# A change to a kernel

A Trainium2 kernel in Tile for eight cores. Each change is traced through the code before it is run; then its result is given, and at the end why.

## The inputs

From the reference program:

~~~python
D_MODEL = 1024
BATCH = 1
SEQ = 1024
DEPTH = 1
N_META = 16
BLOCK = 128
PAD = BLOCK - N_META
WINDOW = 128
A_HEADS = 8
A_KV_HEADS = 2
A_HEAD_DIM = 64
B_HEADS = 8
B_HEAD_DIM = 64
B_Q_RANK = 256
B_KV_RANK = 128
IDX_HEADS = 4
IDX_DIM = 64
TOPK_MAX = 256
N_BUCKETS = 32
MAX_DISTANCE = 128
TOTAL_HEADS = A_HEADS + B_HEADS
D_FF = -(-8 * D_MODEL // (3 * 256)) * 256
EPS = 1e-6
NEG = -1e30
IN_WIDTHS = (A_HEADS * A_HEAD_DIM, A_KV_HEADS * A_HEAD_DIM, A_KV_HEADS * A_HEAD_DIM,
             B_Q_RANK, B_KV_RANK, IDX_HEADS * IDX_DIM, IDX_DIM, IDX_HEADS, 2 * D_MODEL)
IN_SPLITS = tuple(sum(IN_WIDTHS[:i + 1]) for i in range(len(IN_WIDTHS) - 1))
D_IN = sum(IN_WIDTHS)
kernel_name = "hybrid_gated_swa_sink_dsa_mla_block"
_drawn_inputs = setup_float32
def setup_float32(seed: int = 0) -> dict:
    key = jax.random.key(0)
    ks = jax.random.split(key, 24)
    f32 = jnp.float32
    def dense(k, shape, fan_in):
        return jax.random.normal(k, shape, f32) * (fan_in ** -0.5)
    def gain(k, shape):
        return 1.0 + 0.05 * jax.random.normal(k, shape, f32)
    return {
        "x": jax.random.normal(ks[0], (BATCH, SEQ, D_MODEL), f32),
        "meta_tokens": jax.random.normal(ks[1], (N_META, D_MODEL), f32),
        "attn_norm_g": gain(ks[2], (DEPTH, D_MODEL)),
        "w_in": dense(ks[3], (DEPTH, D_MODEL, D_IN), D_MODEL),
        "b_gates": 0.02 * jax.random.normal(ks[4], (DEPTH, 2 * D_MODEL), f32),
        "q_norm_g": gain(ks[5], (DEPTH, B_Q_RANK)),
        "kv_norm_g": gain(ks[6], (DEPTH, B_KV_RANK)),
        "w_uq": dense(ks[7], (DEPTH, B_Q_RANK, B_HEADS * B_HEAD_DIM), B_Q_RANK),
        "w_uk": dense(ks[8], (DEPTH, B_KV_RANK, B_HEADS, B_HEAD_DIM), B_KV_RANK),
        "w_uv": dense(ks[9], (DEPTH, B_KV_RANK, B_HEADS, B_HEAD_DIM), B_KV_RANK),
        "idx_k_ln_g": gain(ks[10], (DEPTH, IDX_DIM)),
        "idx_k_ln_b": 0.02 * jax.random.normal(ks[11], (DEPTH, IDX_DIM), f32),
        "sinks": 0.5 * jax.random.normal(ks[12], (DEPTH, A_HEADS), f32),
        "rel_bias": 0.2 * jax.random.normal(ks[13], (N_BUCKETS, TOTAL_HEADS), f32),
        "w_branch_a": dense(ks[14], (DEPTH, A_HEADS * A_HEAD_DIM, D_MODEL), A_HEADS * A_HEAD_DIM),
        "w_branch_b": dense(ks[15], (DEPTH, B_HEADS * B_HEAD_DIM, D_MODEL), B_HEADS * B_HEAD_DIM),
        "w_out": dense(ks[16], (DEPTH, D_MODEL, D_MODEL), D_MODEL),
        "ffn_norm_g": gain(ks[17], (DEPTH, D_MODEL)),
        "w_ffn_gate": dense(ks[18], (DEPTH, D_MODEL, D_FF), D_MODEL),
        "w_ffn_up": dense(ks[19], (DEPTH, D_MODEL, D_FF), D_MODEL),
        "w_ffn_down": dense(ks[20], (DEPTH, D_FF, D_MODEL), D_FF),
        "final_norm_g": gain(ks[21], (D_MODEL,)),
    }
def setup_float32(seed=0):
    import zlib
    import numpy as np
    out = dict(_drawn_inputs(seed))
    spreads = {}
    factors = {'attn_norm_g': 3.31,
     'b_gates': 8.0,
     'q_norm_g': 8.0,
     'kv_norm_g': 7.14,
     'idx_k_ln_g': 5.895,
     'idx_k_ln_b': 8.0,
     'sinks': 64.0,
     'rel_bias': 2.898,
     'ffn_norm_g': 6.502}
    for name, (base, spread) in spreads.items():
        noise = np.random.default_rng([zlib.crc32(name.encode()), seed]).standard_normal(out[name].shape)
        drawn = base * np.exp(spread * noise) if base else spread * noise
        out[name] = jnp.asarray(drawn.astype(out[name].dtype))
    for name, factor in factors.items():
        out[name] = (out[name] * factor).astype(out[name].dtype)
    return out
def setup_inputs():
    return {k: jnp.asarray(v).astype(jnp.bfloat16) for k, v in setup_float32(0).items()}
~~~

## The kernel

This version passes the check below. Parts that the changes do not touch are left out, as marked.

~~~python
import statistics
import numpy as np
import ml_dtypes
from concourse import bass, mybir
G8 = [list(range(8))]
BF = mybir.dt.bfloat16
F32 = mybir.dt.float32
F32R = mybir.dt.float32r
ACT = mybir.ActivationFunctionType
ALU = mybir.AluOpType
AX = mybir.AxisListType
NEG = -1e30
NW = 15
NGU = 6
NLW = 14
NPT = 2
NWARM = 10
PIECES = ((0, 512), (512, 512))
TOPK = 256
ROUNDS = 14
FULL = 26
EPS = 1e-6
def input_shard_spec():
    return {}
def t5_bucket(d):
    dd = np.maximum(d, 1).astype(np.float32)
    large = 16 + (np.log(dd / np.float32(16)) / np.float32(np.log(8.0)) * 16).astype(np.int32)
    return np.where(d < 16, d, np.minimum(large, 31))
def build_consts():
    bf = ml_dtypes.bfloat16
    c = {}
    c["identb"] = np.eye(128).astype(bf)
    c["identf"] = np.eye(128).astype(np.float32)
    p = np.arange(128)
    rep = np.zeros((128, 8, 128), np.float32)
    for b in range(8):
        for r in range(16):
            rep[b * 16 + r, b, r::16] = NEG
    c["rep"] = rep.astype(bf)
    y = np.arange(1152)
    lim = 128 * (p // 16 + 1) + p % 16
    c["cm"] = np.where(y[None] <= lim[:, None], 0.0, NEG).astype(bf)
    z = np.arange(368)
    oha = np.zeros((128, 4, 368), np.float32)
    ohb = np.zeros((128, 4, 368), np.float32)
    dm = np.zeros((128, 4, 16), np.float32)
    for q in range(128):
        ri, bk = q // 32, q % 32
        for t in range(4):
            d = 4 * t + ri + 240 - z
            bu = t5_bucket(np.maximum(d, 0))
            oha[q, t] = (bu == bk) & (d >= 0) & (d < 128)
            ohb[q, t] = np.where(d >= 0, (bu == bk).astype(np.float32) - (bk == 31), 0)
            dm[q, t, 4 * t + ri] = 1
    hs = np.zeros((128, 2, 4, 128), np.float32)
    for q in range(128):
        for t in range(4):
            for e in range(2):
                hs[q, 0, t, 64 * e:64 * e + 64] = q // 16 == 4 * e + t
                hs[q, 1, t, 64 * e:64 * e + 64] = q // 16 == 2 * t + e
    c["hs"] = hs.astype(bf)
    c["oha"], c["ohb"], c["dm"] = oha.astype(bf), ohb.astype(bf), dm.astype(bf)
    d = (p % 16)[:, None] + 240 - z[None]
    rowc = np.zeros((8, 128, 5 + 2 * ROUNDS), np.float32)
    nd = statistics.NormalDist()
    for core in range(8):
        for q in range(128):
            n = 17 + 128 * (q // 16) + 16 * core + q % 16
            act = n > TOPK
            rowc[core, q, 0] = -nd.inv_cdf(min(TOPK / n, 0.995))
            for i in range(ROUNDS):
                rowc[core, q, 5 + i] = (2.1 if n < 280 else 0.7) * 2.0 ** -i
                rowc[core, q, 5 + ROUNDS + i] = -rowc[core, q, 5 + i] / 2
            rowc[core, q, 2] = act
            rowc[core, q, 3] = 0.0 if act else -1e29
            rowc[core, q, 4] = 0.0 if act else 2048.0
    c["rowc"] = rowc
    c["nega"] = np.where((d >= 0) & (d < 128), 0.0, NEG).astype(bf)
    return c
def kernel(tc, ins, outs):
    nc = tc.nc
    out = outs[0]
    V, S, T, P, SY = nc.vector, nc.scalar, nc.tensor, nc.gpsimd, nc.sync
    cst = {k: nc.inline_tensor(v, name="cst_" + k) for k, v in build_consts().items()}
    sync_dep = mybir.DependencyInfo(mybir.DependencyClass.Sync, mybir.DependencyReason.DATA)
    nosync = mybir.DependencyInfo(mybir.DependencyClass.NoSync, mybir.DependencyReason.DATA)
    def behind(inst, first):
        tc.add_manual_dep(inst.ins, first.ins.name, nosync, reason="engine order")
    def after(load, trig):
        tc.add_manual_dep(load.ins, trig.ins.name, sync_dep, reason="bulk load behind the exchange")
    w_in = ins["w_in"][0].rearrange("(a p) f -> p a f", p=128)
    xv = ins["x"][0].rearrange("(b c r) d -> c b r d", b=8, c=8, r=16)
    with tc.sbuf_pool(name="sb", bufs=1) as pool:
        pguard = [tc.psum_pool(name="psA", bufs=1)]
        pp = [pguard[0].__enter__()]
        nbig, nsm = [2], [4]
        def psum_phase(name, big_bufs, s_bufs):
            pguard[0].__exit__(None, None, None)
            if name is None:
                return
            pguard[0] = tc.psum_pool(name=name, bufs=1, reuse_waits="tile")
            pp[0] = pguard[0].__enter__()
            nbig[0], nsm[0] = big_bufs, s_bufs
# ... lines 104 to 107 left out
        def mk(pl):
            def f(name, shape, dt, **kw):
                return pl.tile(shape, dt, name=name, **kw)
            return f
        keep, sb, sf = mk(pool), mk(pe), mk(p1)
        def ps(shape, dt=F32):
            return pp[0].tile(shape, dt, name="pss", tag="s", bufs=nsm[0])
        def psa(shape, dt=F32):
            return pp[0].tile(shape, dt, name="psa", tag="a", bufs=2)
        def psb(shape, dt=F32):
            return pp[0].tile(shape, dt, name="psbig", tag="big", bufs=nbig[0])
        def wtile():
            return keep("w", [128, 2048], BF, tag="w", bufs=NW)
        wi = keep("wslot", [128, 11808], BF, tag="wslot")[:].rearrange("p (a f) -> p a f", a=8)
        identb = keep("identb", [128, 128], BF)
        identf = keep("identf", [128, 128], F32)
        x_sb = keep("x_sb", [128, 1024], BF)
        veca = sf("veca", [10, 128], BF)
        vec = sf("vec", [27, 128], BF)
        meta = sf("meta", [16, 1024], BF)
        S.dma_start(out=identb[:], in_=cst["identb"][:])
        SY.dma_start(out=veca[0:8], in_=ins["attn_norm_g"][0].rearrange("(a p) -> a p", p=128))
        pid = SY.partition_id()
        S.dma_start(out=wi[:, :, 1408:1476], in_=w_in[:, :, 1408:1476])
        SY.dma_start(out=x_sb[:], in_=xv[bass.ds(pid, 1)][0])
        S.dma_start(out=identf[:], in_=cst["identf"][:])
        S.dma_start(out=wi[:, :, 1152:1408], in_=w_in[:, :, 1152:1408])
        SY.dma_start(out=veca[8:9].rearrange("o (t d) -> o t d", t=2), in_=ins["idx_k_ln_g"][0:1].unsqueeze(1).broadcast_to([1, 2, 64]))
        SY.dma_start(out=veca[9:10].rearrange("o (t d) -> o t d", t=2), in_=ins["idx_k_ln_b"][0:1].unsqueeze(1).broadcast_to([1, 2, 64]))
        SY.dma_start(out=meta[:], in_=ins["meta_tokens"][:, :])
        rowc = sb("rowc", [128, 5 + 2 * ROUNDS], F32)
        SY.dma_start(out=rowc[:], in_=cst["rowc"][bass.ds(pid, 1)][0])
        cmk = sb("cmk", [128, 1040], BF)
        SY.dma_start(out=cmk[:], in_=cst["cm"][:, bass.ds(112 - pid * 16, 1040)])
        SY.dma_start(out=wi[:, :, 768:1152], in_=w_in[:, :, 768:1152])
        SY.dma_start(out=wi[:, :, 512:768], in_=w_in[:, :, 512:768])
        SY.dma_start(out=vec[24:26], in_=ins["q_norm_g"][0].rearrange("(a p) -> a p", p=128))
        SY.dma_start(out=vec[26:27], in_=ins["kv_norm_g"][0].rearrange("(a p) -> a p", p=128))
        SY.dma_start(out=vec[0:8], in_=ins["ffn_norm_g"][0].rearrange("(a p) -> a p", p=128))
        SY.dma_start(out=vec[8:24], in_=ins["b_gates"][0].rearrange("(a p) -> a p", p=128))
# ... lines 148 to 159 left out
        S.activation(out=dact[:], in_=mhalf[:, 0:1], func=ACT.Exp)
# ... lines 161 to 165 left out
        vta = keep("vta", [128, 10], F32)
        V.tensor_copy(vta[:, 0:8], vta_ps[:])
        def rstd_of(alloc, name, ssq, n, rows, k=1):
            ms = alloc(name + "_ms", [rows, k], F32)
            V.tensor_scalar(out=ms[:], in0=ssq, scalar1=1.0 / n, scalar2=EPS, op0=ALU.mult, op1=ALU.add)
            r = alloc(name + "_r", [rows, k], F32)
            P.tensor_tensor(out=r[:], in0=ms[:], in1=mhalf[0:rows, 0:k], op=ALU.pow)
            return r
        xgh = sb("xgh", [128, 8, 144], BF)
        xgl = sb("xgl", [128, 8, 144], BF)
        junka = keep("junka", [128, 1024], BF)
        ssq1 = sf("ssq1", [128, 1], F32)
        S.activation(out=junka[:], in_=x_sb[:], func=ACT.Square, accum_out=ssq1[:])
        tmps = []
        for hf in range(2):
# ... lines 181 to 189 left out
        for hf in range(2):
# ... lines 191 to 194 left out
        V.tensor_copy(vta[:, 8:10], lnp[:, 8:10])
        rs = rstd_of(sb, "rx", ssq1[:], 1024, 128)
        rs2 = sf("rs2", [128, 1], F32)
        V.tensor_tensor(out=rs2[:], in0=rs[:], in1=rs[:], op=ALU.mult)
        def proj(o, c0, n, m0, m, first_after=None):
            k = 0
            for s_ in (xgh, xgl):
                for a in range(8):
                    mm = T.matmul(o, lhsT=s_[:, a, m0:m0 + m], rhs=wi[:, a, c0:c0 + n], start=k == 0, stop=k == 15)
                    if k == 0 and first_after is not None:
                        behind(mm, first_after)
                    k += 1
        def ik_chain(name, pik, r1, r1sq, rows, dst):
            st = sf(name + "_st", [rows, 6], F32)
            V.bn_stats(out=st[:], in_=pik)
            mv = sf(name + "_mv", [rows, 2], F32)
            V.bn_aggr(out=mv[:], in_=st[:])
            t = sf(name + "_t", [rows, 1], F32)
            V.tensor_scalar(out=t[:], in0=mv[:, 1:2], scalar1=r1sq, scalar2=EPS, op0=ALU.mult, op1=ALU.add)
            r = sf(name + "_r", [rows, 1], F32)
            P.tensor_tensor(out=r[:], in0=t[:], in1=mhalf[0:rows, 0:1], op=ALU.pow)
            rr = sf(name + "_rr", [rows, 1], F32)
            V.tensor_tensor(out=rr[:], in0=r[:], in1=r1, op=ALU.mult)
            xc = sf(name + "_xc", [rows, 2, 64], F32)
            V.tensor_scalar(out=xc[:], in0=pik.unsqueeze(1).broadcast_to([rows, 2, 64]), scalar1=mv[:, 0:1], scalar2=rr[:], op0=ALU.subtract, op1=ALU.mult)
            pt = ps([128, rows])
            T.transpose(pt[:], xc[:].rearrange("p t d -> p (t d)"), identf[0:rows, 0:rows])
            S.activation(out=dst[:, 0], in_=pt[:], func=ACT.Identity, scale=vta[:, 8:9], bias=vta[:, 9:10])
            y = sf(name + "_y", [128, rows], F32)
            V.tensor_scalar(out=y[:], in0=pt[:], scalar1=vta[:, 8:9], scalar2=vta[:, 9:10], op0=ALU.mult, op1=ALU.add)
            V.tensor_tensor(out=dst[:, 1], in0=y[:], in1=dst[:, 0], op=ALU.subtract)
        pK = ps([128, 68])
        proj(pK[:], 1408, 68, 0, 128)
        ik_mine = sf("ik_mine", [128, 2, 128], BF)
        ik_chain("ik", pK[:, 0:64], rs[:], rs2[:], 128, ik_mine[:])
        iw = sb("iw", [128, 4], F32)
        V.tensor_scalar(out=iw[:], in0=pK[:, 64:68], scalar1=rs[:], scalar2=None, op0=ALU.mult)
        ik_all = sb("ik_all", [128, 8, 2, 128], BF)
        with tc.collective(replica_groups=G8, shared_outs=[ik_all[:]], sems=1) as cc:
            (r1,) = cc.sems
            inc = cc.remote_dma_broadcast_einops(ik_all[:], ik_mine[:], remote_sem=r1, repeat="R p k f -> S p R k f")
            cc.wait_inc(r1, inc, acquire=[ik_all[:]])
            trig1 = cc.last_trigger
        pI = psb([128, 256])
        proj(pI[:], 1152, 256, 0, 128)
        iqhl = sf("iqhl", [128, 4, 2, 64], BF)
        piq = pI[:].rearrange("p (h d) -> p h d", h=4)
        S.activation(out=iqhl[:, :, 0], in_=piq, func=ACT.Copy, scale=rs[:])
        V.scalar_tensor_tensor(out=iqhl[:, :, 1], in0=piq, scalar=rs[:], in1=iqhl[:, :, 0], op0=ALU.mult, op1=ALU.subtract)
        pt = ps([128, 4, 128], BF)
        for h in range(4):
            T.transpose(pt[:, h], iqhl[:, h].rearrange("p k d -> p (k d)"), identb[:])
        iqT = sb("iqT", [128, 4, 128], BF)
        V.tensor_copy(iqT[:], pt[:])
        tp = ps([128, 8, 16], BF)
        for a in range(8):
            T.transpose(tp[:, a], meta[:, a * 128:(a + 1) * 128], identb[0:16, 0:16])
        mtf = sf("mtf", [128, 8, 16], F32)
        V.tensor_tensor(out=mtf[:], in0=tp[:], in1=vta[:, 0:8].unsqueeze(2).broadcast_to([128, 8, 16]), op=ALU.mult)
        V.tensor_copy(xgh[:, :, 128:144], mtf[:])
        V.tensor_tensor(out=xgl[:, :, 128:144], in0=mtf[:], in1=xgh[:, :, 128:144], op=ALU.subtract)
        ssqm = sf("ssqm", [16, 1], F32)
        S.activation(out=junka[0:16], in_=meta[:], func=ACT.Square, accum_out=ssqm[:])
        rsm = rstd_of(sf, "rm", ssqm[:], 1024, 16)
        rsm2 = sf("rsm2", [16, 1], F32)
        V.tensor_tensor(out=rsm2[:], in0=rsm[:], in1=rsm[:], op=ALU.mult)
        pMk = ps([16, 64])
        proj(pMk[:], 1408, 64, 128, 16)
        ikM = sb("ikM", [128, 2, 16], BF)
        ik_chain("im", pMk[:], rsm[:], rsm2[:], 16, ikM[:])
        def nat(dst):
            return dst.rearrange("p (b c r) -> p b c r", c=8, r=16)
        def gat(src):
            return src.rearrange("p c (b r) -> p b c r", b=8)
        acc = sb("acc", [128, 1040], F32, tag="acc")
        sc = sb("sc", [128, 1040], F32, tag="sc")
        hm = sb("hm", [128, 4], F32)
        hst = sb("hst", [128, 4, 2], F32)
        plm = ps([128, 4, 16])
        for h in range(4):
            for k in range(2):
                T.matmul(plm[:, h], lhsT=iqT[:, h], rhs=ikM[:, k], start=k == 0, stop=k == 1)
        rlm = sb("rlm", [128, 4, 16], F32)
        S.activation(out=rlm[:], in_=plm[:], func=ACT.Relu)
        for h in range(4):
            pl = psb([128, 1024])
            for i in range(2):
                for k in range(2):
                    lastmm = T.matmul(nat(pl[:, 512 * i:512 + 512 * i]), lhsT=iqT[:, h], rhs=gat(ik_all[:, :, k])[:, 4 * i:4 * i + 4], start=k == 0, stop=k == 1)
            rl = sb("rl", [128, 1040], F32, tag="rl", bufs=2)
            S.activation(out=rl[:, 16:1040], in_=pl[:], func=ACT.Relu, accum_out=hm[:, h:h + 1])
            P.tensor_copy(rl[:, 0:16], rlm[:, h])
            P.tensor_tensor(out=hst[:, h, 0:1], in0=hm[:, h:h + 1], in1=iw[:, h:h + 1], op=ALU.mult)
            P.tensor_tensor(out=hst[:, h, 1:2], in0=hst[:, h, 0:1], in1=hst[:, h, 0:1], op=ALU.mult)
            if h:
                P.tensor_tensor(out=hst[:, h], in0=hst[:, h], in1=hst[:, h - 1], op=ALU.add)
            if h == 0:
                V.scalar_tensor_tensor(out=acc[:], in0=rl[:], scalar=iw[:, 0:1], in1=cmk[:], op0=ALU.mult, op1=ALU.add)
            else:
                o = sc if h == 3 else acc
                V.scalar_tensor_tensor(out=o[:], in0=rl[:], scalar=iw[:, h:h + 1], in1=acc[:], op0=ALU.mult, op1=ALU.add)
        vt_ps = ps([128, 27], BF)
        T.transpose(vt_ps[:], vec[:], identb[0:27, 0:27])
        vt = keep("vt", [128, 27], F32)
        V.tensor_copy(vt[:], vt_ps[:])
        xs = sf("xs", [128, 1024], BF)
        V.tensor_scalar(out=xs[:], in0=x_sb[:], scalar1=rs[:], scalar2=None, op0=ALU.mult)
        ms_ = sf("ms_", [16, 1024], BF)
        V.tensor_scalar(out=ms_[:], in0=meta[:], scalar1=rsm[:], scalar2=None, op0=ALU.mult)
        hnT = sb("hnT", [128, 8, 144], BF)
        for hf in range(2):
            tp = ps([128, 4, 144], BF)
            for a in range(4):
                ch = hf * 4 + a
                T.transpose(tp[:, a, 0:128], xs[:, ch * 128:(ch + 1) * 128], identb[:])
                T.transpose(tp[:, a, 128:144], ms_[:, ch * 128:(ch + 1) * 128], identb[0:16, 0:16])
            sl = slice(hf * 4, hf * 4 + 4)
            V.tensor_tensor(out=hnT[:, sl], in0=tp[:], in1=vta[:, sl].unsqueeze(2).broadcast_to([128, 4, 144]), op=ALU.mult)
        pQ = ps([128, 128])
        proj(pQ[:], 1024, 128, 0, 128, lastmm)
        bkv = sf("bkv", [128, 128], F32)
        S.activation(out=bkv[:], in_=pQ[:], func=ACT.Copy, scale=rs[:])
        ssc = sf("ssc", [128, 1], F32)
        S.activation(out=junka[:, 0:128], in_=bkv[:], func=ACT.Square, accum_out=ssc[:])
        def rstd_pool(alloc, name, ssq, n, rows):
            ms = alloc(name + "_ms", [rows, 1], F32)
            P.tensor_scalar(out=ms[:], in0=ssq, scalar1=1.0 / n, scalar2=EPS, op0=ALU.mult, op1=ALU.add)
            r = alloc(name + "_r", [rows, 1], F32)
            P.tensor_tensor(out=r[:], in0=ms[:], in1=mhalf[0:rows, 0:1], op=ALU.pow)
            return r
        rc = rstd_pool(sf, "rc", ssc[:], 128, 128)
        cn = sf("cn", [128, 128], F32)
        P.tensor_scalar(out=cn[:], in0=bkv[:], scalar1=rc[:], scalar2=None, op0=ALU.mult)
        cpk = sf("cpk", [128, 128], F32R)
        pt = ps([128, 128])
        T.transpose(pt[:], cn[:], identf[:])
        S.activation(out=cpk[:], in_=pt[:], func=ACT.Copy, scale=vt[:, 26:27])
        kvpk = sf("kvpk", [128, 2, 128], BF)
        pkv = ps([128, 2, 144])
        for k in range(2):
            for a in range(8):
                mm = T.matmul(pkv[:, k], lhsT=wi[:, a, 512 + 128 * k:640 + 128 * k], rhs=hnT[:, a], start=a == 0, stop=a == 7)
                if a == 0:
                    behind(mm, lastmm)
        S.copy(kvpk[:], pkv[:, :, 0:128])
        c_all = sb("c_all", [128, 8, 128], F32R)
        kv_all = sb("kv_all", [128, 8, 2, 128], BF)
        with tc.collective(replica_groups=G8, shared_outs=[c_all[:], kv_all[:]], sems=2) as cc:
            inc = cc.remote_dma_broadcast_einops(c_all[:], cpk[:], remote_sem=cc.sems[0], repeat="R p f -> S p R f")
            inc = cc.remote_dma_broadcast_einops(kv_all[:], kvpk[:], remote_sem=cc.sems[1], repeat="R p k f -> S p R k f")
# ... lines 345 to 355 left out
        S.activation(out=cm_[:], in_=pMc[:], func=ACT.Copy, scale=rsm[:])
        ssq3 = sf("ssq3", [16, 1], F32)
        S.activation(out=junka[0:16, 0:128], in_=cm_[:], func=ACT.Square, accum_out=ssq3[:])
        r3 = rstd_pool(sf, "rcm", ssq3[:], 128, 16)
        P.tensor_scalar(out=cm_[:], in0=cm_[:], scalar1=r3[:], scalar2=None, op0=ALU.mult)
# ... lines 361 to 364 left out
        S.activation(out=cM[:], in_=pt[:], func=ACT.Copy, scale=vt[:, 26:27])
        S.activation(out=cMb[:], in_=pt[:], func=ACT.Copy, scale=vt[:, 26:27])
        late = []
        def load(q, o, i, trig=None):
            ld = q.dma_start(out=o, in_=i)
            after(ld, trig or trig1)
            return ld
# ... lines 372 to 374 left out
        P.tensor_scalar(out=sd[:], in0=hst[:, 3, 1:2], scalar1=2.14 / 1024 ** 2, scalar2=1e-35, op0=ALU.mult, op1=ALU.add)
        P.tensor_tensor(out=sd[:], in0=sd[:], in1=half[:], op=ALU.pow)
        mean = sb("mean", [128, 1], F32)
        P.tensor_scalar(out=mean[:], in0=hst[:, 3, 0:1], scalar1=1.0 / 1024, scalar2=None, op0=ALU.mult)
        cand = sb("cand", [128, 1], F32)
        V.scalar_tensor_tensor(out=cand[:], in0=sd[:], scalar=rowc[:, 0:1], in1=mean[:], op0=ALU.mult, op1=ALU.add)
        stp = sb("stp", [128, 2, ROUNDS], F32)
        V.tensor_scalar(out=stp[:], in0=rowc[:, 5:5 + 2 * ROUNDS].rearrange("p (t i) -> p t i", t=2), scalar1=sd[:], scalar2=None, op0=ALU.mult)
        cntb = sb("cntb", [128, ROUNDS], F32)
        cnt = cntb[:, 0:1]
        V.tensor_scalar(out=junk[:], in0=sc[:], scalar1=cand[:], scalar2=None, op0=ALU.is_ge, op1=ALU.add, accum_out=cnt)
        base = sb("base0", [128, 1], F32)
        V.tensor_tensor(out=base[:], in0=cand[:], in1=stp[:, 1, 0:1], op=ALU.add)
        d = sb("d0", [128, 1], F32)
        V.scalar_tensor_tensor(out=d[:], in0=cnt, scalar=TOPK - 0.5, in1=stp[:, 0, 0:1], op0=ALU.is_ge, op1=ALU.mult)
# ... lines 390 to 399 left out
        V.tensor_tensor(out=nbase[:], in0=base[:], in1=stp[:, 1, ROUNDS - 1:ROUNDS], op=ALU.subtract)
        V.tensor_tensor(out=hi[:], in0=nbase[:], in1=d[:], op=ALU.add)
# ... lines 402 to 407 left out
        V.scalar_tensor_tensor(out=cntb[:], in0=cntb[:], scalar=TOPK - 0.5, in1=cntb[:], op0=ALU.is_lt, op1=ALU.mult)
        V.tensor_scalar(out=gt[:], in0=sc[:], scalar1=hi[:], scalar2=None, op0=ALU.is_ge)
        V.tensor_reduce(out=chi[:], in_=cntb[:], axis=AX.X, op=ALU.max)
        V.scalar_tensor_tensor(out=acc[:], in0=gt[:], scalar=NEG, in1=sc[:], op0=ALU.mult, op1=ALU.add)
        V.tensor_scalar(out=chi[:], in0=chi[:], scalar1=-1.0, scalar2=float(TOPK), op0=ALU.mult, op1=ALU.add)
        m8 = sb("m8", [128, 8], F32)
        v_max = V.max(out=m8[:], in_=acc[:])
        V.tensor_scalar(out=need[:], in0=chi[:], scalar1=8.0, scalar2=1.0, op0=ALU.min, op1=ALU.max)
        oh8 = sb("oh8", [128, 8], F32)
        thr = sb("thr", [128, 1], F32)
        V.scalar_tensor_tensor(out=oh8[:], in0=i8[:], scalar=need[:], in1=m8[:], op0=ALU.is_equal, op1=ALU.mult, accum_out=thr[:])
        V.scalar_tensor_tensor(out=thr[:], in0=thr[:], scalar=rowc[:, 2:3], in1=rowc[:, 3:4], op0=ALU.mult, op1=ALU.add)
        V.tensor_scalar(out=eq[:], in0=sc[:], scalar1=thr[:], scalar2=None, op0=ALU.is_equal)
        V.tensor_scalar(out=oh8[:], in0=m8[:], scalar1=thr[:], scalar2=None, op0=ALU.is_gt, op1=ALU.add, accum_out=cgt[:])
        V.tensor_tensor_scan(out=acc[:], data0=eq[:], data1=eq[:], initial=0.0, op0=ALU.add, op1=ALU.bypass)
        V.scalar_tensor_tensor(out=need[:], in0=chi[:], scalar=cgt[:], in1=rowc[:, 4:5], op0=ALU.subtract, op1=ALU.add)
        V.tensor_scalar(out=eq[:], in0=acc[:], scalar1=need[:], scalar2=1e-30, op0=ALU.is_gt, op1=ALU.mult)
        unsel = sb("unsel", [128, 1], F32)
        V.scalar_tensor_tensor(out=sel[:], in0=sc[:], scalar=thr[:], in1=eq[:], op0=ALU.subtract, op1=ALU.is_lt, accum_out=unsel[:])
        bad = sb("bad", [128, 1], F32)
        V.tensor_scalar(out=bad[:], in0=unsel[:], scalar1=float(1040 - TOPK), scalar2=rowc[:, 2:3], op0=ALU.not_equal, op1=ALU.mult)
# ... lines 429 to 432 left out
        wuq = sb("wuq", [128, 2, 512], BF)
        load(SY, wuq[:], ins["w_uq"][0].rearrange("(a p) f -> p a f", p=128))
        wuk = sb("wuk", [128, 512], BF)
        load(SY, wuk[:], ins["w_uk"][0].rearrange("c h d -> c (h d)"))
        oha = sb("oha", [128, 4, 256], BF)
        ohb = sb("ohb", [128, 4, 256], BF)
        ngA = sb("ngA", [128, 256], BF)
        load(SY, oha[:], cst["oha"][:, :, bass.ds(112 - pid * 16, 256)])
        load(SY, ohb[:], cst["ohb"][:, :, bass.ds(112 - pid * 16, 256)])
        load(SY, ngA[:], cst["nega"][:, bass.ds(112 - pid * 16, 256)])
        dmt = sb("dmt", [128, 4, 16], BF)
        load(SY, dmt[:], cst["dm"][:])
        rel = sb("rel", [128, 16], BF)
        for i in range(4):
            load(SY, rel[32 * i:32 * i + 32], ins["rel_bias"][:, :])
        sinkb = sb("sinkb", [128, 1], BF)
        for h in range(8):
            load(SY, sinkb[16 * h:16 * h + 16], ins["sinks"][0:1, h:h + 1].broadcast_to([16, 1]))
        hsel = keep("hsel", [128, 2, 4, 128], BF)
        load(SY, hsel[:], cst["hs"][:])
        rep = sb("rep", [128, 8, 128], BF)
        load(SY, rep[:], cst["rep"][:])
        wuv = keep("wuv", [128, 512], BF)
        load(SY, wuv[:], ins["w_uv"][0].rearrange("c h d -> c (h d)"))
        wgts = []
        for q in range(8):
            wgts.append(wtile()[:].rearrange("p (a f) -> p a f", a=8))
            load(SY, wgts[q], w_in[:, :, 1476 + 256 * q:1732 + 256 * q], trig1 if q < 4 else trig2)
        wat = [wtile()[:].rearrange("p (g n) -> p g n", g=2) for _ in range(2)]
        wav = ins["w_branch_a"][0].rearrange("(k g d) n -> k d g n", k=2, g=4)
        for q in range(2):
            for k in range(2):
                load(SY, wat[q][64 * k:64 * k + 64], wav[k][:, 2 * q:2 * q + 2], trig2)
        wbt = [wtile()[:].rearrange("p (g n) -> p g n", g=2) for _ in range(2)]
        wbv = ins["w_branch_b"][0].rearrange("(a p) n -> p a n", p=128)
        for q in range(2):
            load(SY, wbt[q], wbv[:, 2 * q:2 * q + 2], trig2)
        wot = [wtile()[:].rearrange("p (g n) -> p g n", g=2) for _ in range(4)]
        wov = ins["w_out"][0].rearrange("(a p) n -> p a n", p=128)
        for q in range(4):
            load(SY, wot[q], wov[:, 2 * q:2 * q + 2], trig2)
        gfin = keep("gfin", [128, 1024], BF)
        load(SY, gfin[:], ins["final_norm_g"][:].partition_broadcast(128), trig2)
        m16 = keep("m16", [128, 16], F32)
        P.tensor_copy(m16[:], identf[:, 0:16])
        for h in range(1, 8):
            P.tensor_tensor(out=m16[:], in0=m16[:], in1=identf[:, 16 * h:16 * h + 16], op=ALU.add)
        def spread(E_, alloc, name, rd, br, psx):
            hi_ = alloc(name + "_hi", [128, 8, 16], BF)
            lo_ = alloc(name + "_lo", [128, 8, 16], BF)
            f_ = alloc(name + "_f", [128, 8, 16], F32)
            E_.tensor_tensor(out=f_[:], in0=rd.unsqueeze(2).broadcast_to([128, 8, 16]), in1=m16[:].unsqueeze(1).broadcast_to([128, 8, 16]), op=ALU.mult)
            E_.tensor_copy(hi_[:], f_[:])
            E_.tensor_tensor(out=lo_[:], in0=f_[:], in1=hi_[:], op=ALU.subtract)
            pr_ = psx([128, 4, 128])
            for t in range(4):
                for i, x_ in enumerate((hi_, lo_)):
                    T.matmul(pr_[:, t], lhsT=hsel[:, br, t], rhs=x_[:].rearrange("p b r -> p (b r)"), start=i == 0, stop=i == 1)
            r_ = alloc(name + "_R", [128, 4, 128], F32)
            S.copy(r_[:], pr_[:])
            return r_
        pQ = ps([128, 256])
        proj(pQ[:], 768, 256, 0, 128)
        bq = sb("rl", [128, 1040], F32, tag="rl", bufs=2)[:, 0:256]
        S.activation(out=bq, in_=pQ[:], func=ACT.Copy, scale=rs[:])
        ssq = sb("ssq", [128, 1], F32)
        S.activation(out=junka[:, 0:256], in_=bq, func=ACT.Square, accum_out=ssq[:])
        rq = rstd_pool(sb, "rq", ssq[:], 256, 128)
        pt = ps([128, 2, 128])
        for k in range(2):
            qn = st("qn%d" % k, [128, 128], F32)
            S.activation(out=qn[:], in_=bq[:, 128 * k:128 * k + 128], func=ACT.Copy, scale=rq[:])
            T.transpose(pt[:, k], qn[:], identf[:])
        qnT = st("qnT", [128, 2, 128], F32R)
        for k in range(2):
            S.activation(out=qnT[:, k], in_=pt[:, k], func=ACT.Copy, scale=vt[:, 24 + k:25 + k])
        wuqr = st("wuqr", [128, 2, 512], F32R)
        P.tensor_copy(wuqr[:], wuq[:])
# ... lines 511 to 535 left out
        S.activation(out=aqr[:].rearrange("p g k d -> p k g d"), in_=paq[:].rearrange("p (k g d) -> p k g d", k=2, g=4), func=ACT.Copy, scale=0.125)
# ... lines 537 to 543 left out
        LA = st("LA", [128, 2, 4, 8, 16], BF)
# ... lines 545 to 553 left out
        BAB = sb("BAB", [128, 2, 256], BF)
# ... lines 555 to 561 left out
        P.tensor_scalar(out=nsink[:], in0=sinkb[:], scalar1=-1.0, scalar2=None, op0=ALU.mult)
# ... lines 563 to 584 left out
        RA = []
        def branch_scores(qd):
            pa = psa([128, 2, 256])
            for i in range(2):
                b = 2 * qd + i
                T.matmul(pa[:, i], lhsT=identb[:], rhs=(BA1[:] if b == 0 else BAB[:, 0]), start=True, stop=False)
                lw = qpk[:, b].rearrange("p h r -> p (h r)")
                if b == 0:
                    T.matmul(pa[:, i, 112:128], lhsT=lw, rhs=akM[:], start=False, stop=False)
                    T.matmul(nat(pa[:, i, 128:256]), lhsT=lw, rhs=akg[:, 0:1], start=False, stop=True)
                else:
                    T.matmul(nat(pa[:, i]), lhsT=lw, rhs=akg[:, b - 1:b + 1], start=False, stop=True)
            q2 = slice(2 * qd, 2 * qd + 2)
            V.tensor_reduce(out=mxA[:, q2], in_=pa[:], axis=AX.X, op=ALU.max, negate=True)
            V.tensor_scalar(out=negm[:, q2], in0=mxA[:, q2], scalar1=nsink[:], scalar2=None, op0=ALU.min)
            for i in range(2):
                b = 2 * qd + i
                S.activation(out=prA[:, b], in_=pa[:, i], func=ACT.Exp, bias=negm[:, b:b + 1], accum_out=smA[:, b:b + 1])
        def branch_sums():
            es = st("es", [128, 8], F32)
            S.activation(out=es[:], in_=negm[:], func=ACT.Exp, bias=sink[:])
            V.tensor_tensor(out=es[:], in0=es[:], in1=smA[:], op=ALU.add)
            V.reciprocal(out=es[:], in_=es[:])
            RA.append(spread(V, st, "RA", es[:], 0, psa))
        pTs = {}
        def branch_t(hf):
            pt = psa([128, 4, 2, 128], BF)
            for i in range(4):
                for k in range(2):
                    T.transpose(pt[:, i, k], prA[:, 4 * hf + i, 128 * k:128 * k + 128], identb[:])
            tg = ("junk", "eq")[hf]
            pTs[hf] = sb(tg, [128, 1040], BF, tag=tg)[:, 0:1024].rearrange("p (i k n) -> p i k n", i=4, k=2)
            (V.tensor_copy if hf else S.copy)(pTs[hf], pt[:])
        def branch_m(hf):
            po = psa([128, 4, 8, 16])
            for i in range(4):
                b = 4 * hf + i
                for k in range(2):
                    T.matmul(po[:, i].rearrange("p h r -> p (h r)"), lhsT=avR[:, b + k], rhs=pTs[hf][:, i, k], start=k == 0, stop=k == 1)
            for e in range(2):
                sl = slice(64 * e, 64 * e + 64)
                V.tensor_tensor(out=oaT[sl, :, 4 * hf:4 * hf + 4], in0=po[sl, :, 4 * e:4 * e + 4].rearrange("p b g r -> p g b r"),
                                in1=RA[0][sl, :, 64 * hf:64 * hf + 64].rearrange("p g (b r) -> p g b r", b=4), op=ALU.mult)
        gT = keep("gT", [128, 16, 128], BF)
        bgh = sb("bgh", [128, 16], F32)
        P.tensor_scalar(out=bgh[:], in0=vt[:, 8:24], scalar1=0.5, scalar2=None, op0=ALU.mult)
        for t2 in range(4):
            pg = psb([128, 2, 512])
            for i in range(4):
                t = 4 * t2 + i
                for a in range(8):
                    mm = T.matmul(pg[:, i % 2, 128 * (i // 2):128 * (i // 2) + 128], lhsT=wgts[t // 2][:, a, 128 * (t % 2):128 * (t % 2) + 128], rhs=hnT[:, a, 0:128], start=a == 0, stop=a == 7)
                    if t == 8 and a == 0:
                        after(mm, v_max)
                S.activation(out=gT[:, t], in_=pg[:, i % 2, 128 * (i // 2):128 * (i // 2) + 128], func=ACT.Tanh, scale=0.5, bias=bgh[:, t:t + 1])
        taT = keep("taT", [128, 8, 128], BF)
        oaTf = oaT[:].rearrange("p g b r -> p g (b r)")
        def gate_a(hf):
            pA = psa([128, 4, 128])
            for i in range(4):
                dcol = slice(128 * (4 * hf + i), 128 * (4 * hf + i) + 128)
                for k in range(4):
                    T.matmul(pA[:, i], lhsT=wat[k // 2][:, k % 2, dcol], rhs=oaTf[:, k], start=k == 0, stop=k == 3)
            V.scalar_tensor_tensor(out=taT[:, 4 * hf:4 * hf + 4], in0=gT[:, 4 * hf:4 * hf + 4], scalar=1.0, in1=pA[:], op0=ALU.add, op1=ALU.mult)
        gv = ins["w_ffn_gate"][0].rearrange("(a p) n -> p a n", p=128)
        uv = ins["w_ffn_up"][0].rearrange("(a p) n -> p a n", p=128)
        dv = ins["w_ffn_down"][0].rearrange("(a p) n -> p a n", p=128)
        wgu, wdn = [], []
        def gu_load(t, alloc):
            pair = []
            for src in (gv, uv):
                w = alloc()[:].rearrange("p (a f) -> p a f", a=8)
                load(SY, w, src[:, :, 256 * t:256 * t + 256], trig2)
                pair.append(w)
            wgu.append(pair)
        def dn_load(i, w):
            w = w.rearrange("p (a f) -> p a f", a=2)
            load(SY, w, dv[:, 2 * i:2 * i + 2], trig2)
            wdn.append(w)
        gu_load(0, wtile)
        gu_load(1, wtile)
        wsl2 = keep("wslot", [128, 11808], BF, tag="wslot")
        for t in range(2, NGU):
            gu_load(t, wtile)
        psum_flag = ps([1, 1])
        fl = T.matmul(psum_flag[:], lhsT=bad[:], rhs=ones1[:], start=True, stop=True)
        behind(fl, mm)
        flag = sb("flag", [1, 1], mybir.dt.int32)
        V.tensor_copy(flag[:], psum_flag[:])
        rv = V.value_load(flag[0:1, 0:1], min_val=0, max_val=256)
        with tc.If(rv > 0):
            am = sb("am", [128, 1], F32)
            lo = sb("lo", [128, 1], F32)
            st2 = sb("st2", [128, 1], F32)
            V.tensor_scalar(out=acc[:], in0=sc[:], scalar1=-1e29, scalar2=None, op0=ALU.is_gt)
            V.tensor_tensor(out=acc[:], in0=acc[:], in1=sc[:], op=ALU.mult)
            V.tensor_reduce(out=am[:], in_=acc[:], axis=AX.X, op=ALU.max, apply_absolute_value=True)
            V.tensor_scalar(out=lo[:], in0=am[:], scalar1=-1.01, scalar2=-1e-30, op0=ALU.mult, op1=ALU.add)
            for i in range(FULL):
                V.tensor_scalar(out=st2[:], in0=am[:], scalar1=2.03 * 2.0 ** (-i - 1), scalar2=1e-30, op0=ALU.mult, op1=ALU.add)
                V.tensor_tensor(out=cand[:], in0=lo[:], in1=st2[:], op=ALU.add)
                V.tensor_scalar(out=gt[:], in0=sc[:], scalar1=cand[:], scalar2=None, op0=ALU.is_ge, op1=ALU.add, accum_out=cgt[:])
                V.scalar_tensor_tensor(out=cgt[:], in0=cgt[:], scalar=TOPK - 0.5, in1=st2[:], op0=ALU.is_ge, op1=ALU.mult)
                V.tensor_tensor(out=lo[:], in0=lo[:], in1=cgt[:], op=ALU.add)
            V.tensor_tensor(out=hi[:], in0=lo[:], in1=st2[:], op=ALU.add)
            V.tensor_scalar(out=gt[:], in0=sc[:], scalar1=hi[:], scalar2=None, op0=ALU.is_ge, op1=ALU.add, accum_out=cgt[:])
            V.tensor_scalar(out=eq[:], in0=sc[:], scalar1=lo[:], scalar2=None, op0=ALU.is_ge)
            V.tensor_tensor(out=eq[:], in0=eq[:], in1=gt[:], op=ALU.subtract)
            V.tensor_scalar(out=need[:], in0=cgt[:], scalar1=-1.0, scalar2=TOPK + 0.5, op0=ALU.mult, op1=ALU.add)
            V.tensor_tensor_scan(out=acc[:], data0=eq[:], data1=eq[:], initial=0.0, op0=ALU.add, op1=ALU.bypass)
            V.scalar_tensor_tensor(out=eq[:], in0=acc[:], scalar=need[:], in1=eq[:], op0=ALU.is_le, op1=ALU.mult)
            V.tensor_tensor(out=eq[:], in0=eq[:], in1=gt[:], op=ALU.add)
            V.tensor_scalar(out=sel[:], in0=eq[:], scalar1=-1.0, scalar2=1.0, op0=ALU.mult, op1=ALU.add)
        psum_phase("psB", 2, 2)
        latT = keep("latT", [128, 8, 8, 16], BF)
        cg = gat(c_all[:])
        smB = keep("smB", [128, 9], F32)
        FILL = {7: [lambda: branch_scores(0), lambda: branch_scores(1)], 6: [lambda: branch_scores(2)], 5: [lambda: branch_scores(3), lambda: branch_t(0)],
                4: [lambda: branch_t(1)], 3: [branch_sums, lambda: branch_m(0)], 2: [lambda: branch_m(1)], 1: [lambda: gate_a(0)], 0: [lambda: gate_a(1)]}
        for b in range(7, -1, -1):
            nk = 128 * (b + 1)
            pss = psb([128, 1024])
            psm = ps([128, 16]) if b == 7 else pss[:, nk:nk + 16]
            lw = qab[:, b].rearrange("p h r -> p (h r)")
            psm = psm[:] if b == 7 else psm
            early_sel = b < 7
            def mask(o, c, m, first):
                T.matmul(o, lhsT=rep[:, b], rhs=sel[:, c:c + m], start=first, stop=not first)
            for (j, m) in PIECES:
                m = min(m, nk - j)
                if m <= 0:
                    continue
                if early_sel:
                    mask(pss[:, j:j + m], 16 + j, m, True)
                T.matmul(nat(pss[:, j:j + m]), lhsT=lw, rhs=cg[:, j // 128:(j + m) // 128], start=not early_sel, stop=early_sel and j + m <= 128 * (b - 1))
                near = [(i, kb) for i, kb in enumerate((b - 1, b)) if j <= 128 * kb < j + m]
                for i, kb in near:
                    T.matmul(pss[:, 128 * kb:128 * kb + 128], lhsT=identb[:], rhs=BAB[:, 1, 128 * i:128 * i + 128], start=False, stop=early_sel and (i, kb) == near[-1])
            if early_sel:
                mask(psm, 0, 16, True)
            T.matmul(psm, lhsT=lw, rhs=cM[:], start=not early_sel, stop=early_sel and b != 0)
            if b == 0:
                T.matmul(psm, lhsT=identb[:], rhs=BAB[:, 1, 112:128], start=False, stop=True)
            if not early_sel:
                mask(psm, 0, 16, False)
                for (j, m) in PIECES:
                    mask(pss[:, j:j + m], 16 + j, m, False)
            pr = sb("pr", [128, 1152], BF, tag="pr", bufs=2) if b % 2 else sb("rl", [128, 1040], F32, tag="rl", bufs=2)[:].bitcast(BF)[:, 0:1152]
            P.memset(pr[:, nk + 16:nk + 128], 0.0)
            mx = sb("mx", [128, 2], F32, tag="mx", bufs=2)
# ... lines 735 to 744 left out
            if b == 0:
# ... lines 746 to 748 left out
                RB = spread(V, keep, "RB", rdB[:], 1, psa)
# ... lines 750 to 775 left out
        psum_phase("psC", 2, 4)
        def late_w():
            return sl_("lw", [128, 2048], BF, tag="lw", bufs=NLW)
        for t in range(NGU, 11):
# ... lines 780 to 789 left out
        V.tensor_tensor(out=obT[:], in0=po[:], in1=RB[:], op=ALU.mult)
        mxT = sl_("mxT", [128, 8, 128], BF)
        for hf in range(4):
# ... lines 793 to 803 left out
        for hf, (c0, n) in enumerate(((0, 512), (512, 256), (768, 256))):
# ... lines 805 to 813 left out
        pw = psb([128, 512])
        for i in range(NWARM):
            T.matmul(pw[:], lhsT=identb[:], rhs=mxT[:].rearrange("p a n -> p (a n)")[:, 0:512], start=i == 0, stop=i == NWARM - 1)
        V.scalar_tensor_tensor(out=ssh[:, 3:4], in0=ssh[:, 2:3], scalar=1.0 / 1024, in1=ssh[:, 3:4], op0=ALU.mult, op1=ALU.add)
        rh = sl_("rh", [128, 1], F32)
        P.tensor_tensor(out=rh[:], in0=ssh[:, 3:4], in1=mhalf[:, 0:1], op=ALU.pow)
        hsn = sl_("hsn", [128, 1024], BF)
        V.tensor_scalar(out=hsn[:], in0=h_sb[:], scalar1=rh[:], scalar2=None, op0=ALU.mult)
        hn2 = sl_("hn2", [128, 8, 128], BF)
        for hf in range(2):
# ... lines 824 to 872 left out
~~~

## The check

Each version is built for the chip and then run in the instruction-level simulator with its race detector on. The run must end, and the outputs must be finite and agree with the reference within bounds. A version can fail by a data race, a semaphore race, a deadlock, NaN or inf, wrong values, a read of memory that it has not written, or a refusal by the build. The simulator fills memory that was never written with NaN and refuses most reads of bytes that still belong to an earlier tile. Tile gives a tile its slot at its first write; tiles of one tag take their slots in the order in which the code first writes them, while other ready work may be reordered; a deadlock over slots is found when the kernel is built. The race detector takes semaphore waits and drains, with what follows from them, as order. Queue order serves between TensorE's matmuls and transposes, except in the row-tile case below; on another engine it does not order a compute instruction's write after an earlier compute instruction's read, whatever the distance. It also counts as data races, when nothing orders them, two engines on one PSUM bank and 32-partition quadrant, reads included; two matmuls from different row tiles of one tiling mode into one bank and quadrant; and two Pool instructions in which different Q7 cores both read or both write the same 16 partitions, the cores being counted from each operand's start partition. A wait on an engine's compute instruction covers its earlier compute instructions. Most reads of SBUF or PSUM bytes last written under another tensor's name are refused, padding included.

## Change 1, to the kernel above

~~~diff
--- before.py
+++ after.py
@@ -59,6 +59,7 @@
                 hs[q, 0, t, 64 * e:64 * e + 64] = q // 16 == 4 * e + t
                 hs[q, 1, t, 64 * e:64 * e + 64] = q // 16 == 2 * t + e
     c["hs"] = hs.astype(bf)
+    c["m16"] = (p[:, None] % 16 == np.arange(16)[None]).astype(np.float32)
     c["oha"], c["ohb"], c["dm"] = oha.astype(bf), ohb.astype(bf), dm.astype(bf)
     d = (p % 16)[:, None] + 240 - z[None]
     rowc = np.zeros((8, 128, 5 + 2 * ROUNDS), np.float32)
@@ -226,7 +227,8 @@
         pK = ps([128, 68])
         proj(pK[:], 1408, 68, 0, 128)
         ik_mine = sf("ik_mine", [128, 2, 128], BF)
-        ik_chain("ik", pK[:, 0:64], rs[:], rs2[:], 128, ik_mine[:])
+        with tc.high_priority():
+            ik_chain("ik", pK[:, 0:64], rs[:], rs2[:], 128, ik_mine[:])
         iw = sb("iw", [128, 4], F32)
         V.tensor_scalar(out=iw[:], in0=pK[:, 64:68], scalar1=rs[:], scalar2=None, op0=ALU.mult)
         ik_all = sb("ik_all", [128, 8, 2, 128], BF)
@@ -235,6 +237,18 @@
             inc = cc.remote_dma_broadcast_einops(ik_all[:], ik_mine[:], remote_sem=r1, repeat="R p k f -> S p R k f")
             cc.wait_inc(r1, inc, acquire=[ik_all[:]])
             trig1 = cc.last_trigger
+        tp = ps([128, 8, 16], BF)
+        for a in range(8):
+            T.transpose(tp[:, a], meta[:, a * 128:(a + 1) * 128], identb[0:16, 0:16])
+        mtf = sf("mtf", [128, 8, 16], F32)
+        V.tensor_tensor(out=mtf[:], in0=tp[:], in1=vta[:, 0:8].unsqueeze(2).broadcast_to([128, 8, 16]), op=ALU.mult)
+        V.tensor_copy(xgh[:, :, 128:144], mtf[:])
+        V.tensor_tensor(out=xgl[:, :, 128:144], in0=mtf[:], in1=xgh[:, :, 128:144], op=ALU.subtract)
+        ssqm = sf("ssqm", [16, 1], F32)
+        S.activation(out=junka[0:16], in_=meta[:], func=ACT.Square, accum_out=ssqm[:])
+        rsm = rstd_of(sf, "rm", ssqm[:], 1024, 16)
+        rsm2 = sf("rsm2", [16, 1], F32)
+        P.tensor_tensor(out=rsm2[:], in0=rsm[:], in1=rsm[:], op=ALU.mult)
         pI = psb([128, 256])
         proj(pI[:], 1152, 256, 0, 128)
         iqhl = sf("iqhl", [128, 4, 2, 64], BF)
@@ -246,20 +260,11 @@
             T.transpose(pt[:, h], iqhl[:, h].rearrange("p k d -> p (k d)"), identb[:])
         iqT = sb("iqT", [128, 4, 128], BF)
         V.tensor_copy(iqT[:], pt[:])
-        tp = ps([128, 8, 16], BF)
-        for a in range(8):
-            T.transpose(tp[:, a], meta[:, a * 128:(a + 1) * 128], identb[0:16, 0:16])
-        mtf = sf("mtf", [128, 8, 16], F32)
-        V.tensor_tensor(out=mtf[:], in0=tp[:], in1=vta[:, 0:8].unsqueeze(2).broadcast_to([128, 8, 16]), op=ALU.mult)
-        V.tensor_copy(xgh[:, :, 128:144], mtf[:])
-        V.tensor_tensor(out=xgl[:, :, 128:144], in0=mtf[:], in1=xgh[:, :, 128:144], op=ALU.subtract)
-        ssqm = sf("ssqm", [16, 1], F32)
-        S.activation(out=junka[0:16], in_=meta[:], func=ACT.Square, accum_out=ssqm[:])
-        rsm = rstd_of(sf, "rm", ssqm[:], 1024, 16)
-        rsm2 = sf("rsm2", [16, 1], F32)
-        V.tensor_tensor(out=rsm2[:], in0=rsm[:], in1=rsm[:], op=ALU.mult)
         pMk = ps([16, 64])
         proj(pMk[:], 1408, 64, 128, 16)
+        pw = psb([128, 512])
+        for i in range(4):
+            T.matmul(pw[:], lhsT=identb[:], rhs=wi[:, 0, 768:1280], start=i == 0, stop=i == 3)
         ikM = sb("ikM", [128, 2, 16], BF)
         ik_chain("im", pMk[:], rsm[:], rsm2[:], 16, ikM[:])
         def nat(dst):
@@ -270,20 +275,21 @@
         sc = sb("sc", [128, 1040], F32, tag="sc")
         hm = sb("hm", [128, 4], F32)
         hst = sb("hst", [128, 4, 2], F32)
-        plm = ps([128, 4, 16])
-        for h in range(4):
-            for k in range(2):
-                T.matmul(plm[:, h], lhsT=iqT[:, h], rhs=ikM[:, k], start=k == 0, stop=k == 1)
-        rlm = sb("rlm", [128, 4, 16], F32)
-        S.activation(out=rlm[:], in_=plm[:], func=ACT.Relu)
         for h in range(4):
             pl = psb([128, 1024])
             for i in range(2):
                 for k in range(2):
                     lastmm = T.matmul(nat(pl[:, 512 * i:512 + 512 * i]), lhsT=iqT[:, h], rhs=gat(ik_all[:, :, k])[:, 4 * i:4 * i + 4], start=k == 0, stop=k == 1)
+            if h == 0:
+                plm = ps([128, 4, 16])
+                for hh in range(4):
+                    for k in range(2):
+                        mm = T.matmul(plm[:, hh], lhsT=iqT[:, hh], rhs=ikM[:, k], start=k == 0, stop=k == 1)
+                        if hh == 0 and k == 0:
+                            behind(mm, lastmm)
             rl = sb("rl", [128, 1040], F32, tag="rl", bufs=2)
             S.activation(out=rl[:, 16:1040], in_=pl[:], func=ACT.Relu, accum_out=hm[:, h:h + 1])
-            P.tensor_copy(rl[:, 0:16], rlm[:, h])
+            S.activation(out=rl[:, 0:16], in_=plm[:, h], func=ACT.Relu)
             P.tensor_tensor(out=hst[:, h, 0:1], in0=hm[:, h:h + 1], in1=iw[:, h:h + 1], op=ALU.mult)
             P.tensor_tensor(out=hst[:, h, 1:2], in0=hst[:, h, 0:1], in1=hst[:, h, 0:1], op=ALU.mult)
             if h:
@@ -292,24 +298,27 @@
                 V.scalar_tensor_tensor(out=acc[:], in0=rl[:], scalar=iw[:, 0:1], in1=cmk[:], op0=ALU.mult, op1=ALU.add)
             else:
                 o = sc if h == 3 else acc
-                V.scalar_tensor_tensor(out=o[:], in0=rl[:], scalar=iw[:, h:h + 1], in1=acc[:], op0=ALU.mult, op1=ALU.add)
+                last_stt = V.scalar_tensor_tensor(out=o[:], in0=rl[:], scalar=iw[:, h:h + 1], in1=acc[:], op0=ALU.mult, op1=ALU.add)
         vt_ps = ps([128, 27], BF)
         T.transpose(vt_ps[:], vec[:], identb[0:27, 0:27])
         vt = keep("vt", [128, 27], F32)
-        V.tensor_copy(vt[:], vt_ps[:])
+        S.copy(vt[:], vt_ps[:])
         xs = sf("xs", [128, 1024], BF)
-        V.tensor_scalar(out=xs[:], in0=x_sb[:], scalar1=rs[:], scalar2=None, op0=ALU.mult)
+        S.activation(out=xs[:], in_=x_sb[:], func=ACT.Copy, scale=rs[:])
         ms_ = sf("ms_", [16, 1024], BF)
-        V.tensor_scalar(out=ms_[:], in0=meta[:], scalar1=rsm[:], scalar2=None, op0=ALU.mult)
+        S.activation(out=ms_[:], in_=meta[:], func=ACT.Copy, scale=rsm[:])
         hnT = sb("hnT", [128, 8, 144], BF)
         for hf in range(2):
             tp = ps([128, 4, 144], BF)
             for a in range(4):
                 ch = hf * 4 + a
-                T.transpose(tp[:, a, 0:128], xs[:, ch * 128:(ch + 1) * 128], identb[:])
+                hm_ = T.transpose(tp[:, a, 0:128], xs[:, ch * 128:(ch + 1) * 128], identb[:])
+                if ch == 0:
+                    behind(hm_, lastmm)
                 T.transpose(tp[:, a, 128:144], ms_[:, ch * 128:(ch + 1) * 128], identb[0:16, 0:16])
-            sl = slice(hf * 4, hf * 4 + 4)
-            V.tensor_tensor(out=hnT[:, sl], in0=tp[:], in1=vta[:, sl].unsqueeze(2).broadcast_to([128, 4, 144]), op=ALU.mult)
+            for a in range(4):
+                ch = hf * 4 + a
+                S.activation(out=hnT[:, ch], in_=tp[:, a], func=ACT.Copy, scale=vta[:, ch:ch + 1])
         pQ = ps([128, 128])
         proj(pQ[:], 1024, 128, 0, 128, lastmm)
         bkv = sf("bkv", [128, 128], F32)
@@ -448,6 +457,8 @@
         sinkb = sb("sinkb", [128, 1], BF)
         for h in range(8):
             load(SY, sinkb[16 * h:16 * h + 16], ins["sinks"][0:1, h:h + 1].broadcast_to([16, 1]))
+        m16 = keep("m16", [128, 16], F32)
+        load(SY, m16[:], cst["m16"][:])
         hsel = keep("hsel", [128, 2, 4, 128], BF)
         load(SY, hsel[:], cst["hs"][:])
         rep = sb("rep", [128, 8, 128], BF)
@@ -473,10 +484,6 @@
             load(SY, wot[q], wov[:, 2 * q:2 * q + 2], trig2)
         gfin = keep("gfin", [128, 1024], BF)
         load(SY, gfin[:], ins["final_norm_g"][:].partition_broadcast(128), trig2)
-        m16 = keep("m16", [128, 16], F32)
-        P.tensor_copy(m16[:], identf[:, 0:16])
-        for h in range(1, 8):
-            P.tensor_tensor(out=m16[:], in0=m16[:], in1=identf[:, 16 * h:16 * h + 16], op=ALU.add)
         def spread(E_, alloc, name, rd, br, psx):
             hi_ = alloc(name + "_hi", [128, 8, 16], BF)
             lo_ = alloc(name + "_lo", [128, 8, 16], BF)
@@ -628,15 +635,24 @@
         gT = keep("gT", [128, 16, 128], BF)
         bgh = sb("bgh", [128, 16], F32)
         P.tensor_scalar(out=bgh[:], in0=vt[:, 8:24], scalar1=0.5, scalar2=None, op0=ALU.mult)
-        for t2 in range(4):
-            pg = psb([128, 2, 512])
-            for i in range(4):
-                t = 4 * t2 + i
+        pgs = [psb([128, 2, 512]) for _ in range(2)]
+        def gate(t):
+            o = pgs[(t % 4) // 2][:, t % 2, 128 * (t // 4):128 * (t // 4) + 128]
+            for a in range(8):
+                m_ = T.matmul(o, lhsT=wgts[t // 2][:, a, 128 * (t % 2):128 * (t % 2) + 128], rhs=hnT[:, a, 0:128], start=a == 0, stop=a == 7)
+                pass
+            S.activation(out=gT[:, t], in_=o, func=ACT.Tanh, scale=0.5, bias=bgh[:, t:t + 1])
+            return m_
+        for t in range(12):
+            mm = gate(t)
+        def gates_late():
+            pg_ = psa([128, 4, 128])
+            for t in range(12, 16):
+                i = t - 12
                 for a in range(8):
-                    mm = T.matmul(pg[:, i % 2, 128 * (i // 2):128 * (i // 2) + 128], lhsT=wgts[t // 2][:, a, 128 * (t % 2):128 * (t % 2) + 128], rhs=hnT[:, a, 0:128], start=a == 0, stop=a == 7)
-                    if t == 8 and a == 0:
-                        after(mm, v_max)
-                S.activation(out=gT[:, t], in_=pg[:, i % 2, 128 * (i // 2):128 * (i // 2) + 128], func=ACT.Tanh, scale=0.5, bias=bgh[:, t:t + 1])
+                    T.matmul(pg_[:, i], lhsT=wgts[t // 2][:, a, 128 * (t % 2):128 * (t % 2) + 128], rhs=hnT[:, a, 0:128], start=a == 0, stop=a == 7)
+            for t in range(12, 16):
+                S.activation(out=gT[:, t], in_=pg_[:, t - 12], func=ACT.Tanh, scale=0.5, bias=bgh[:, t:t + 1])
         taT = keep("taT", [128, 8, 128], BF)
         oaTf = oaT[:].rearrange("p g b r -> p g (b r)")
         def gate_a(hf):
@@ -668,7 +684,6 @@
             gu_load(t, wtile)
         psum_flag = ps([1, 1])
         fl = T.matmul(psum_flag[:], lhsT=bad[:], rhs=ones1[:], start=True, stop=True)
-        behind(fl, mm)
         flag = sb("flag", [1, 1], mybir.dt.int32)
         V.tensor_copy(flag[:], psum_flag[:])
         rv = V.value_load(flag[0:1, 0:1], min_val=0, max_val=256)
@@ -701,6 +716,7 @@
         smB = keep("smB", [128, 9], F32)
         FILL = {7: [lambda: branch_scores(0), lambda: branch_scores(1)], 6: [lambda: branch_scores(2)], 5: [lambda: branch_scores(3), lambda: branch_t(0)],
                 4: [lambda: branch_t(1)], 3: [branch_sums, lambda: branch_m(0)], 2: [lambda: branch_m(1)], 1: [lambda: gate_a(0)], 0: [lambda: gate_a(1)]}
+        FILL.setdefault(2, []).append(gates_late)
         for b in range(7, -1, -1):
             nk = 128 * (b + 1)
             pss = psb([128, 1024])
~~~

### Trace

1. Hunks in order.
 - `c["m16"]`: a new float32 constant [128,16].
 - `tc.high_priority()` around the first `ik_chain`: scheduling only; that chain uses one `"s"` PSUM tile.
 - The meta block (`tp`, `mtf`, `xgh`/`xgl` columns 128:144, `rsm`, `rsm2`) moves above `pI`; `rsm2` moves from V to P.
 - `pw`: a new `"big"` tile, four matmuls, never read.
 - `plm`: now written inside `h == 0`, read by S into `rl[:, 0:16]`; `rlm` is gone.
 - `vt`, `xs`, `ms_`, `hnT`: moved from V to S.
 - `m16`: loaded by DMA instead of built on P.
 - Gates 0..11 use two `"big"` tiles; gates 12..15 move to `gates_late`, tag `"a"`, in phase psB.
 - `behind(fl, mm)` and `after(mm, v_max)` are removed.
 - `FILL[2]` grows by one entry.

2. Is the new `m16` equal to the old? The old one summed `identf[:, 16*h:16*h+16]` for h = 0..7, so partition p has its 1 in column p − 16h, which is p % 16. The new test is `p[:, None] % 16 == np.arange(16)[None]`. For p = 0, 37 and 127 the columns are 0, 5 and 15 in both. `p` is bound before that line. The DMA is F32 to F32, [128,16] to [128,16], on SY, which needs no cast. All bytes are written by `load(SY, m16[:], ...)` under the name that `spread` reads, and the tile comes from `keep`, so it outlives phase psB.

3. Does the moved meta block read anything early? `meta` is loaded by SY near the top, `vta[:, 0:8]` is copied before, and `mhalf` and `rstd_of` were already in use for `rx`. `xgh[:, :, 128:144]` is still written before `pMk` projects from m0 = 128. The earlier projections read only columns 0:128, a disjoint range. `rsm2` is a [16,1] SBUF product on P, legal there, both inputs starting at partition 0. It reads `rsm`, which P wrote on the same core's 16 partitions. `rsm2` feeds V in `ik_chain("im", ...)`, a cross-engine read that Tile gives a semaphore.

4. Can the `"s"` slots lock? There are four. The code order is now pK, pt(ik), tp(meta), pt(iq), pMk, pt(im), plm, vt_ps, tp, tp, pQ. pK ends with `iw`; pt(ik) ends with S and V reads in the chain; tp(meta) ends with `mtf`; pt(iq) with `iqT`. None of these reads needs a later `"s"` tile. `plm` lives until the h = 3 copy, one slot held, and the loop writes no other `"s"` tile. No cycle.

5. What does `pw` do to `"big"`? The tag has two slots of two banks: four banks, plus four for `"s"`, eight in all. The order is pI, pw, pl0, pl1, pl2, pl3. `pw` has only its four matmuls as accessors, so it is released after the last. Its operand `wi[:, 0, 768:1280]` spans columns loaded by `768:1152` on SY and `1152:1408` on S, neither load waiting on a trigger, so every byte is written. The output is 512 F32, exactly one bank. Nothing reads it, so values cannot change.

6. Does the `plm` move make a loop? At h = 0, `lastmm` is the fourth matmul into pl0, and `behind(mm, lastmm)` puts plm's first matmul later on the same PE queue. `plm` needs `iqT` and `ikM`, both done without pl. rl0 needs pl0 and plm; V's h = 0 operation then runs; rl2 takes rl0's slot afterwards; pl2 needs S's read of pl0. Every edge points backwards. `rl[:, 0:16]` comes from S's Relu of `plm[:, h]`, the same values as P's copy of `rlm`, and `accum_out` still covers only `rl[:, 16:1040]`. S reads plm's bank only after PE wrote all eight matmuls, which Tile orders by bank.

7. Are the new S operations legal? `xs` and `ms_` use Copy with a per-partition scale, SBUF to SBUF, with `rs` [128,1] and `rsm` [16,1]. `hnT[:, ch]` reads bf16 PSUM `tp[:, a]`, 144 elements; the Trainium skill's PSUM page allows ScalarE reads of any dtype at a multiple of the element size, and offset 288·a bytes meets it. `vta[:, ch:ch + 1]` is written for ch 0..7. hf = 0 fills ch 0..3 and hf = 1 fills 4..7, so all of `hnT` is written. `S.copy(vt[:], vt_ps[:])` reads 27 bf16 per partition into F32 SBUF. `behind(hm_, lastmm)` names the h = 3 matmul, whose inputs do not depend on `hnT`.

8. Gate indices. t = 0 goes to pgs[0] bank 0, columns 0:128; t = 3 to pgs[1] bank 1, columns 0:128; t = 4 to pgs[0] bank 0, columns 128:256; t = 11 to pgs[1] bank 1, columns 256:384. No two share columns. Question: does t = 4's `start` spoil t = 0? By the Trainium skill's PSUM page `first_mm` clears bits, not data, and t = 0's group is already closed. Could PE write bank 0 for t = 4 while S reads t = 0 there? It is one tensor, so Tile serializes the pair. Two tiles for two slots, and no later `"big"` tile in psA is printed.

9. `gates_late`: is everything still alive? It runs as the second entry of `FILL[2]`, in phase psB where `"a"` has two banks (big 4 + s 2 + a 2 = 8). `pg_` is 4×128 F32, one bank, four closed groups, then four Tanh reads. `hnT` and `bgh` come from `sb`, the pool that `sb("pr", ...)` still uses in that loop. Columns 12..15 of `gT` are written there; `gate_a` reads only 0..7, after gates 0..7. The consumers of 8..15 lie in omitted lines after the loop's gate work. The lines that run `FILL` are left out, but key 2 already existed.

10. Weight slots: do wgts[6], wgts[7], held longer, lock the 15 slots? Tiles 0..14 are wgts0..7, wat, wbt, wot0..2. Tile 15 (wot3) takes wgts0's slot; 16..19 (gu 0 and 1) take wgts1..4; 20 takes wgts5. Tile 21 now waits until `gates_late` at b = 2, and 22 likewise; 23 and 24 wait for `gate_a` at b = 1 and 0. Tiles 21 and 22 are gu 2's up and gu 3's gate weights, which `gates_late` does not read. `gates_late` needs wgts6, wgts7 (already loaded on trig2), `hnT` and an `"a"` bank. The release therefore does not depend on the waiting loads. Loads of later `"w"` tiles wait behind 21 by tag order, and phase psB consumes none of them. No cycle follows.

11. Removed edges: `behind(fl, mm)` was NoSync, engine order only. `fl` still depends on `bad` through data, and `bad` on V's selection, not on the gates. If `fl` precedes the gates on PE, they only start later. `after(mm, v_max)` ordered time, not data: gate 8 reads `wgts[4]` and `hnT`, which V's `max` does not touch.

12. Weighing: no fault found. The riskiest new access is `gates_late` reading wgts[6], wgts[7] in psB while 15 slots are oversubscribed; it is closed by those tiles' loads depending only on `trig2`, and by tiles 21 and 22 being unused before the FFN. The expectation is that the version passes, with the slot schedule and unseen lines as the remaining doubt.

Verdict before the run: it passes the check (chance of passing: 86 in 100).

### Result

The version passed the check.

## Why change 1 passed

A near version read memory that it had not written, or went out of bounds:

~~~text
concourse.bass_interp.WorkerFailure: Worker process crashed during simulation: 1 (exit code 1), 2 (exit code 1), 3 (exit code 1), 4 (exit code 1), 6 (exit code 1), 8 (exit code 1)
Worker 1 raised RuntimeError: Attempt to read data for sbuf tensor hst_386 (id: 63) accessed memory that's uninitialized
(The other workers' errors are in this exception's `raised`, and on stderr.)
~~~

From that version to this one (the hunks that bear on the fault; 7 others are left out):

~~~diff
--- before.py
+++ after.py
@@ -296,12 +283,12 @@
             if h == 0:
                 plm = ps([128, 4, 16])
-                for h in range(4):
+                for hh in range(4):
                     for k in range(2):
-                        T.matmul(plm[:, h], lhsT=iqT[:, h], rhs=ikM[:, k], start=k == 0, stop=k == 1)
-                rlm = sb("rlm", [128, 4, 16], F32)
-                S.activation(out=rlm[:], in_=plm[:], func=ACT.Relu)
+                        mm = T.matmul(plm[:, hh], lhsT=iqT[:, hh], rhs=ikM[:, k], start=k == 0, stop=k == 1)
+                        if hh == 0 and k == 0:
+                            behind(mm, lastmm)
             rl = sb("rl", [128, 1040], F32, tag="rl", bufs=2)
             S.activation(out=rl[:, 16:1040], in_=pl[:], func=ACT.Relu, accum_out=hm[:, h:h + 1])
-            P.tensor_copy(rl[:, 0:16], rlm[:, h])
+            S.activation(out=rl[:, 0:16], in_=plm[:, h], func=ACT.Relu)
             P.tensor_tensor(out=hst[:, h, 0:1], in0=hm[:, h:h + 1], in1=iw[:, h:h + 1], op=ALU.mult)
             P.tensor_tensor(out=hst[:, h, 1:2], in0=hst[:, h, 0:1], in1=hst[:, h, 0:1], op=ALU.mult)
~~~

The easiest place to break is the `plm` block, now placed inside `for h in range(4)` under `if h == 0`. Python leaves an inner loop's variable at its last value, so the inner loop needs its own name. The line `for hh in range(4):` provides it. `h` stays 0 for the rest of the first trip, `if h:` is false, and `hst[:, 0]` starts the running sum.

The near version wrote `for h in range(4):` there. After that loop `h` was 3 in the first outer trip, so P wrote `hst[:, 3, 0:1]` and `hst[:, 3, 1:2]`. Then `if h:` held, and the add read `hst[:, h - 1]`, that is `hst[:, 2]`, which nothing had written. The message names `hst_386` as uninitialized and no instruction; of the printed reads of `hst`, only this add takes elements that nothing had written. The rule comes from Python's scoping in the code and from the check's refusal of unwritten memory.

The new S read `plm[:, h]` also relies on the kept index: its four trips read `plm[:, 0]` to `plm[:, 3]`, all filled by the `hh` loop.

On a chip. No chip run of this version is shown, and a pass in the simulator leaves that open.

The trace in hindsight. The forecast was right, but the trace did not test the deciding point. Step 6 follows the moved `plm` block for cycles and values and says nothing of the inner variable `hh`, on which `if h:` and the `hst` indices of the first trip rest.

Step 10 is false in "23 and 24 wait for `gate_a` at b = 1 and 0": each `gate_a` call runs k = 0..3 over `wat[k // 2]`, so both wat tiles are last read by `gate_a(1)`, and both slots free at b = 0. The conclusion of no cycle stands.

Step 9 rests on left-out lines for what runs `FILL` and what reads `gT` columns 8..15. The pass settles the slot schedule and those readers for the simulator.

To carry over. When a block with its own loop is moved inside another Python loop, check that the inner variable does not rebind the outer one, then follow every later index and `if` on the outer name through the first trip.
